# A change to a kernel

A Trainium2 kernel in raw Bass. Each change is traced through the code before it is run; then its result is given, and at the end why.

## The inputs

From the reference program:

~~~python
D_MODEL = 1024
BATCH = 1
SEQ = 1024
DEPTH = 2
N_MIXERS = 2
EPS = 1e-6
ROPE_THETA = 500000.0
GM_CHUNK = 128
GM_WIDTH = 2 * D_MODEL
GM_GROUPS = 8
GM_GROUP_DIM = GM_WIDTH // GM_GROUPS
N_HEADS = 8
HEAD_DIM = D_MODEL // N_HEADS
N_KV_HEADS = 2
ROT_DIM = HEAD_DIM // 4
IDX_HEADS = 8
IDX_DIM = 64
IDX_ROT_DIM = IDX_DIM // 4
TOPK_MAX = 256
Q_BLOCK = 128
B_IN_SIZES = (N_HEADS * HEAD_DIM, N_KV_HEADS * HEAD_DIM, N_KV_HEADS * HEAD_DIM,
              IDX_HEADS * IDX_DIM, IDX_DIM, IDX_HEADS)
B_IN_DIM = sum(B_IN_SIZES)
N_EXPERT_GROUPS = 4
EXPERTS_PER_GROUP = 8
N_EXPERTS = N_EXPERT_GROUPS * EXPERTS_PER_GROUP
EXPERT_TOP_K = 2
D_EXPERT = D_MODEL // 2
MOE_BLOCK = 128
PLE_DIM = 256
N_A_LAYERS = (DEPTH + 1) // 2
N_B_LAYERS = DEPTH // 2
kernel_name = 'hybrid_gmlp_dsa_hmoe'
_drawn_inputs = setup_inputs
def setup_inputs(seed: int = 0) -> dict:
    key = jax.random.key(seed)
    ks = jax.random.split(key, 24)
    f32 = jnp.float32
    def normal(k, shape, fan_in):
        return jax.random.normal(k, shape, f32) * fan_in ** -0.5
    def gain(k, shape, s=0.05):
        return 1.0 + s * jax.random.normal(k, shape, f32)
    positions = (jax.random.randint(ks[2], (BATCH, 1), 0, 1024, dtype=jnp.int32)
                 + jnp.arange(SEQ, dtype=jnp.int32)[None, :])
    return {
        'x': jax.random.normal(ks[0], (BATCH, SEQ, D_MODEL), f32),
        'p': jax.random.normal(ks[1], (DEPTH, BATCH, SEQ, PLE_DIM), f32),
        'positions': positions,
        'mix_norm': gain(ks[3], (DEPTH, D_MODEL)),
        'a_w_in': normal(ks[4], (N_A_LAYERS, D_MODEL, 2 * GM_WIDTH), D_MODEL),
        'a_v_gain': gain(ks[5], (N_A_LAYERS, GM_WIDTH)),
        'a_w_s': normal(ks[6], (N_A_LAYERS, GM_GROUPS, GM_CHUNK, GM_CHUNK), GM_CHUNK),
        'a_b_s': gain(ks[7], (N_A_LAYERS, GM_GROUPS, GM_CHUNK), 0.1),
        'a_w_out': normal(ks[8], (N_A_LAYERS, GM_WIDTH, D_MODEL), GM_WIDTH),
        'b_w_in': normal(ks[9], (N_B_LAYERS, D_MODEL, B_IN_DIM), D_MODEL),
        'b_w_out': normal(ks[10], (N_B_LAYERS, N_HEADS * HEAD_DIM, D_MODEL), N_HEADS * HEAD_DIM),
        'ffn_norm': gain(ks[11], (DEPTH, D_MODEL)),
        'moe_w_group': normal(ks[12], (DEPTH, D_MODEL, N_EXPERT_GROUPS), D_MODEL),
        'moe_b_group': 0.01 * jax.random.normal(ks[13], (DEPTH, N_EXPERT_GROUPS), f32),
        'moe_w_expert': normal(ks[14], (DEPTH, D_MODEL, N_EXPERTS), D_MODEL),
        'moe_b_expert': 0.01 * jax.random.normal(ks[15], (DEPTH, N_EXPERTS), f32),
        'moe_w1': normal(ks[16], (DEPTH, N_EXPERTS, D_MODEL, D_EXPERT), D_MODEL),
        'moe_w3': normal(ks[17], (DEPTH, N_EXPERTS, D_MODEL, D_EXPERT), D_MODEL),
        'moe_w2': normal(ks[18], (DEPTH, N_EXPERTS, D_EXPERT, D_MODEL), D_EXPERT),
        'ple_norm': gain(ks[19], (DEPTH, D_MODEL)),
        'ple_w_gate': normal(ks[20], (DEPTH, D_MODEL, D_MODEL), D_MODEL),
        'ple_w_proj': normal(ks[21], (DEPTH, PLE_DIM, D_MODEL), PLE_DIM),
        'final_norm': gain(ks[22], (D_MODEL,)),
    }
def setup_inputs(seed=0):
    import zlib
    import numpy as np
    out = dict(_drawn_inputs(seed))
    spreads = {}
    factors = {'moe_b_group': 4.568, 'moe_b_expert': 3.202, 'ple_norm': 3.195}
    for name, (base, spread) in spreads.items():
        noise = np.random.default_rng([zlib.crc32(name.encode()), seed]).standard_normal(out[name].shape)
        drawn = base * np.exp(spread * noise) if base else spread * noise
        out[name] = __import__('jax').numpy.asarray(drawn.astype(out[name].dtype))
    for name, factor in factors.items():
        out[name] = (out[name] * factor).astype(out[name].dtype)
    return out
~~~

## The kernel

This version passes the check below. Parts that the changes do not touch are left out, as marked.

~~~python
from contextlib import ExitStack
import numpy as np
import concourse.bass as bass
from concourse import mybir
F32 = mybir.dt.float32
F32R = mybir.dt.float32r
BF16 = mybir.dt.bfloat16
I32 = mybir.dt.int32
ALU = mybir.AluOpType
ACT = mybir.ActivationFunctionType
AX = mybir.AxisListType
ds = bass.ds
P = 128
D = 1024
S = 1024
NT = S // P
KD = D // P
EPS = 1e-6
NEG = -1.0e30
BANK = 512
GM_WIDTH, GM_GROUPS, GM_GROUP_DIM = 2048, 8, 256
N_HEADS, HEAD_DIM, N_KV = 8, 128, 2
ROT, IDX_HEADS, IDX_DIM, IDX_ROT = 32, 8, 64, 16
TOPK = 256
B_IN = N_HEADS * HEAD_DIM + 2 * N_KV * HEAD_DIM + IDX_HEADS * IDX_DIM + IDX_DIM + IDX_HEADS
# ... lines 26 to 44 left out
M_CAUSAL = P
# ... lines 46 to 63 left out
        self.nc, self.ctx = nc, ctx
# ... lines 65 to 68 left out
def stage_tools(core, name):
    nc, ctx = core.nc, ExitStack()
    sems = []
    def clear():
        nc.clear_and_free_semaphores(sems)
        nc.all_engine_barrier(sem_only=True)
    ctx.callback(clear)
    def sb(n, shape, dt=F32):
        return ctx.enter_context(nc.sbuf_tensor(f"{name}_{n}", shape, dt))
    def ps(n, shape, dt=F32):
        return ctx.enter_context(nc.psum_tensor(f"{name}_{n}", shape, dt))
    def sem(n):
        sems.append(nc.alloc_semaphore(f"{name}_{n}"))
        return sems[-1]
    return ctx, sb, ps, sem
# ... lines 84 to 87 left out
    ctx, sb, ps, sem = stage_tools(core, "load")
# ... lines 89 to 92 left out
            def _(sp):
                sp.dma_start(core.h[:], x[0].rearrange("(t p) d -> p t d", p=P)).then_inc(loaded, 16)
                sp.dma_start(core.ident[:], cmat_d[:, M_IDENT:M_IDENT + P]).then_inc(loaded, 16)
                sp.dma_start(core.crow[:], crow_d.to_broadcast([P, N_CROW])).then_inc(loaded, 16)
                sp.wait_ge(loaded, 48)
def stage_norm(core, name, gain, xT=None, parts=None, xn_d=None, y_d=None, out_d=None, ahead=()):
    nc, h = core.nc, core.h
    ctx, sb, ps, sem = stage_tools(core, name)
# ... lines 101 to 110 left out
        chain, inv_ready, rstd_ready, xn_ready = (sem(n) for n in ("chain", "inv_ready", "rstd_ready", "xn_ready"))
# ... lines 112 to 118 left out
        dst = xn_d if xn_d is not None else out_d
# ... lines 120 to 152 left out
                def link(ins):
                    links[0] += 1
                    ins.then_inc(chain, 1)
                    dve.wait_ge(chain, links[0])
# ... lines 157 to 207 left out
    ctx, sb, ps, sem = stage_tools(core, "gin")
    NCH = 2 * GM_CHUNKS
    NJ = NCH * NT
    with ctx:
        raw = sb("raw", [P, 2, KD, BANK])
        hi = sb("hi", [P, 2, KD, BANK], F32R)
        lo = sb("lo", [P, 2, KD, BANK], F32R)
# ... lines 215 to 219 left out
        hi_ready, lo_ready, summed, activated, squared = (sem(n) for n in ("hi_ready", "lo_ready", "summed", "activated", "squared"))
        w_r = rows(w_in)
# ... lines 222 to 238 left out
            def _(pe):
                for j in range(NJ):
                    c, t = divmod(j, NT)
                    if j >= 4:
                        pe.wait_ge(activated, j - 3)
                    for k in range(KD):
                        if t == 0:
                            pe.wait_ge(lo_ready, KD * c + k + 1)
                        last = three_passes(nc, pu[:, j % 4], [part[:, k, t * P:(t + 1) * P] for part in x], (hi[:, c % 2, k], lo[:, c % 2, k]), k == 0, k == KD - 1)
                    last.then_inc(summed, 1)
# ... lines 249 to 287 left out
    ctx, sb, ps, sem = stage_tools(core, "gout")
# ... lines 289 to 291 left out
    NJ = 2 * NT
    with ctx:
        raw = sb("raw", [P, KH, D])
        hi = sb("hi", [P, KH, D], F32R)
        lo = sb("lo", [P, KH, D], F32R)
# ... lines 297 to 300 left out
        upto = sb("upto", [P, P])
# ... lines 302 to 304 left out
        zT = [sb(f"zT_{n}", [P, KH, P], F32R) for n in ("hi", "lo")]
# ... lines 306 to 311 left out
        chain, inv_ready, rv_ready, ws_turned, ws_kept = (sem(n) for n in ("chain", "inv_ready", "rv_ready", "ws_turned", "ws_kept"))
# ... lines 313 to 359 left out
                def turn(j):
                    pe.wait_ge(z_ready, HG * (j + 1))
                    for n in range(2):
                        if j:
                            pe.wait_ge(zlo_ready, 2 * (j - 1) + n + 1)
                        for c in range(4):
                            last = nc.tensor.transpose(pz[:, n, c * P:(c + 1) * P], u[:, j % 2, (4 * n + c) * P:(4 * n + c + 1) * P], core.ident[:])
                        last.then_inc(z_turned, 1)
# ... lines 368 to 422 left out
                def link(ins):
                    links[0] += 1
                    ins.then_inc(chain, 1)
                    dve.wait_ge(chain, links[0])
# ... lines 427 to 483 left out
        self.ctx = ctx = ExitStack()
# ... lines 485 to 501 left out
    ctx, sb, ps, sem = stage_tools(core, name)
# ... lines 503 to 506 left out
        add = sb("add", [P, 2, BANK])
        pt = ps("pt", [P, 2, BANK])
        pg = ps("pg", [P, 2, BANK])
        pp = ps("pp", [P, 2, BANK])
# ... lines 511 to 550 left out
            def _(dve):
                for j in range(2 * NT):
                    t, half = divmod(j, 2)
                    cols = slice(half * BANK, (half + 1) * BANK)
                    dve.wait_ge(g_act, j + 1)
                    dve.wait_ge(p_sum, j + 1)
                    if j >= 2:
                        dve.wait_ge(added, j - 1)
                    nc.vector.tensor_tensor(add[:, half], pp[:, half], gate[:, half], ALU.mult).then_inc(multiplied, 1)
                    dve.wait_ge(multiplied, j + 1)
                    nc.vector.tensor_tensor(h[:, t, cols], h[:, t, cols], add[:, half], ALU.add).then_inc(added, 1)
class RouterWeights:
    def __init__(self, core, name, w_group, b_group, w_expert, b_expert):
        self.ctx = ctx = ExitStack()
        nc = core.nc
        self.w = ctx.enter_context(nc.sbuf_tensor(f"{name}_w", [P, KD, NG + NE], F32))
        self.bias = ctx.enter_context(nc.sbuf_tensor(f"{name}_bias", [P, NG + NE], F32))
        self.loaded = nc.alloc_semaphore(f"{name}_loaded")
# ... lines 569 to 582 left out
    ctx, sb, ps, sem = stage_tools(core, name)
    NL = NG + NE
    with ctx:
        w_b, bias, w_loaded = router.w, router.bias, router.loaded
        lg = sb("lg", [P, NT, NL])
        upto = sb("upto", [P, P])
        before = sb("before", [P, P], BF16)
        ones = sb("ones", [P, P], BF16)
# ... lines 591 to 597 left out
        cnt, ov, c1, c2, c3 = (sb(n, [P, NE]) for n in ("cnt", "ov", "c1", "c2", "c3"))
# ... lines 599 to 607 left out
        upto_in, logits, chain, exp_in, exp_out = (sem(n) for n in ("upto_in", "logits", "chain", "exp_in", "exp_out"))
# ... lines 609 to 612 left out
        def each(col, n):
            return col.unsqueeze(2).to_broadcast([P, NT, n])
        with nc.Block() as block:
            @block.sync
            def _(sp):
                sp.dma_start(upto[:], cmat_d[:, M_UPTO:M_UPTO + P]).then_inc(upto_in, 16)
                ahead(sp)
                sp.wait_ge(scattered, 16 * 2 * NT)
                sp.dma_start(slots[:], slots_d.rearrange("(s b) one -> s (b one)", b=NBC)).then_inc(slots_in, 16)
                sp.wait_ge(slots_in, 16)
            @block.gpsimd
            def _(pool):
                nc.gpsimd.memset(empty[:], NO_ROW).then_inc(pair_ready, 1)
                nc.gpsimd.iota(pair[:].rearrange("p (t c) -> p t c", c=2), [[2 * P, NT], [1, 2]], base=0, channel_multiplier=2).then_inc(pair_ready, 1)
                pool.wait_ge(pair_ready, 2)
                pool.dma_start(slots_d.rearrange("(s b) one -> s (b one)", b=NBC), empty[:]).then_inc(emptied, 16)
                pool.wait_ge(emptied, 16)
                pool.wait_ge(dest_ready, 1)
                for c in range(2 * NT):
                    pool.indirect_dma_start(slots_d, bass.IndirectOffsetOnAxis(ap=dest_i[:, c:c + 1], axis=0), pair[:, c:c + 1], None).then_inc(scattered, 16)
# ... lines 633 to 648 left out
            def _(act):
                act.wait_ge(exp_in, 1)
                nc.scalar.activation(f4b[:], f4a[:], ACT.Exp).then_inc(exp_out, 1)
                act.wait_ge(exp_in, 2)
                nc.scalar.activation(r1[:], m2[:], ACT.Exp).then_inc(exp_out, 1)
# ... lines 654 to 656 left out
                def link(ins):
                    links[0] += 1
                    ins.then_inc(chain, 1)
                    dve.wait_ge(chain, links[0])
# ... lines 661 to 731 left out
class ExpertWeights:
    def __init__(self, core, name, w1, w3, w2):
        self.ctx = ctx = ExitStack()
        nc = core.nc
        self.buffers, self.loaded, self.source = {}, {}, {}
        for n, w, slots, width in (("w1", w1, KD, FE), ("w3", w3, KD, FE), ("w2", w2, KF, D)):
            self.buffers[n] = ctx.enter_context(nc.sbuf_tensor(f"{name}_{n}", [P, 2, slots, width], F32))
            self.loaded[n] = [nc.alloc_semaphore(f"{name}_{n}_in{u}") for u in range(2)]
# ... lines 740 to 750 left out
def stage_experts(core, name, xn_d, y_d, weights, slots, more):
    nc = core.nc
    ctx, sb, ps, sem = stage_tools(core, name)
    with ctx:
# ... lines 755 to 767 left out
        py = ps("py", [P, 2, BANK])
        tables, cleared, passed = sem("tables"), sem("cleared"), sem("passed")
        bound = {}
# ... lines 771 to 774 left out
            loads = {f"{n}_in": weights.loaded[n] if kind == "first" else [sem(f"{kind}_{n}_in")] for n in ("w1", "w3", "w2")}
            return loads | {n: sem(f"{kind}_{n}") for n in names} | {n: [sem(f"{kind}_{n}{u}") for u in range(2 if kind == "first" else 1)] for n in of_buffers}
        first, further = body_semaphores("first"), body_semaphores("further")
# ... lines 778 to 864 left out
        def for_further(eng, step):
            count = eng.value_load(more[0:1, N_MORE:N_MORE + 1], min_val=0, max_val=N_MORE)
# ... lines 867 to 869 left out
        with nc.Block() as block:
            @block.sync
            def _(sp):
                def step(b, u, v):
# ... lines 874 to 889 left out
                count = sp.value_load(more[0:1, N_MORE:N_MORE + 1], min_val=0, max_val=N_MORE)
# ... lines 891 to 900 left out
            def _(pool):
# ... lines 902 to 906 left out
                def step(b, u, v):
# ... lines 908 to 932 left out
            def _(pe):
                def step(b, u, v):
# ... lines 935 to 976 left out
            def _(act):
                def step(b, u, v):
# ... lines 979 to 991 left out
                def more_step(j):
                    act.wait_ge(further["x_turned"], j * 2 + 1)
                    nc.scalar.copy(xgT[:, 0, 0:4], px[:, 0].rearrange("p (k n) -> p k n", n=P)).then_inc(further["xT_act"], 1)
# ... lines 995 to 997 left out
                    nc.scalar.copy(yo[:, 0, 0:BANK], py[:, 0]).then_inc(further["y_act"], 1)
                for_further(act, more_step)
            @block.vector
            def _(dve):
                nc.vector.tensor_scalar(token[:], slots[:], 1, None, ALU.logical_shift_right).then_inc(tables, 1)
                def step(b, u, v):
# ... lines 1004 to 1010 left out
                for b in range(3):
                    step(b, b % 2, b // 2)
                pairs(dve, step, 3, NE - 1)
                step(NE - 1, 1, NE // 2 - 1)
                keep_y_dve(dve, NE - 1, 1, NE // 2 - 1, first)
                for done in first["y_out"]:
                    dve.wait_ge(done, 16 * NE // 2)
                def more_step(j):
# ... lines 1019 to 1022 left out
                    nc.vector.tensor_tensor(gg[:, 0], ph[:, 1], si[:, 0], ALU.mult).then_inc(further["g_ready"], 1)
                    dve.wait_ge(further["g_turned"], j + 1)
                    nc.vector.tensor_copy(gT[:, 0], pt[:].rearrange("p (k n) -> p k n", n=P)).then_inc(further["gT_ready"], 1)
# ... lines 1026 to 1039 stand in the diff
        pos_i = sb("pos_i", [P, NT], I32)
# ... lines 1041 to 1097 stand in the diff
                nc.scalar.activation(sn[:], ang[:], ACT.Sin).then_inc(tables, 1)
# ... lines 1099 to 1105 stand in the diff
                    if c < 2:
                        nc.scalar.copy(qT[:, 4 * c:4 * c + 4, cols], src).then_inc(turned_kept, 1)
                    elif c == 2:
                        nc.scalar.copy(kT[:, :, cols], src[:, 0:2]).then_inc(turned_kept, 1)
                    elif c == 3:
                        nc.scalar.copy(qiT[:, :, cols], src).then_inc(turned_kept, 1)
                    else:
# ... lines 1113 to 1126 stand in the diff
                def link(ins):
                    links[0] += 1
                    ins.then_inc(chain, 1)
                    dve.wait_ge(chain, links[0])
                vec = nc.vector
                dve.wait_ge(pos_in, 16)
# ... lines 1133 to 1141 left out
                dve.sem_inc(angles, 1)
                link(vec.tensor_scalar(s2, a2, np.pi / 2, None, ALU.add))
                link(vec.tensor_scalar(n2, s2, np.pi, None, ALU.is_gt))
                link(vec.scalar_tensor_tensor(s2, n2, -TWO_PI, s2, ALU.mult, ALU.add))
                link(vec.tensor_scalar(s2, s2, PI_MAX, -PI_MAX, ALU.min, ALU.max))
                dve.sem_inc(angles, 1)
                dve.wait_ge(tables, 2)
                def rope(x, heads, dim, half, at, t):
# ... lines 1150 to 1154 left out
                    parts = [b[:, i * n:(i + 1) * n].rearrange("p (h d) -> p h d", d=half) for b in (ta, tb) for i in range(2)]
                    for out, a, b in zip(parts, (x1, x2, x2, x1), (c_b, s_b, c_b, s_b)):
                        ins = vec.tensor_tensor(out, a, b, ALU.mult)
# ... lines 1158 to 1165 stand in the diff
                        rope(row, 4, HEAD_DIM, HQ, 0, t)
                    elif c == 2:
                        rope(row[:, 0:N_KV * HEAD_DIM], N_KV, HEAD_DIM, HQ, 0, t)
                        link(vec.tensor_copy(v[:, t], row[:, N_KV * HEAD_DIM:BANK]))
                    elif c == 3:
                        rope(row, IDX_HEADS, IDX_DIM, HI, HQ, t)
                    else:
                        rope(row[:, 0:IDX_DIM], 1, IDX_DIM, HI, HQ, t)
# ... lines 1174 to 1247 stand in the diff
                def link(ins):
                    links[0] += 1
# ... lines 1250 to 1312 stand in the diff
    GH = N_HEADS // N_KV
    with ctx:
        causal = sb("causal", [P, 2, 2 * P])
        lg = sb("lg", [P, 2, S])
        pr = sb("pr", [P, GH, S])
        prT = sb("prT", [P, 2, GH, P])
        mx, nm, sm, rs = (sb(n, [P, NT * N_HEADS]) for n in ("mx", "nm", "sm", "rs"))
        pq = ps("pq", [P, 2, S])
        pt = ps("pt", [P, 2, BANK])
        po = ps("po", [P, 2, BANK])
        consts, cleared, q_sum, max_ready, nm_ready, exp_ready, rs_ready, p_ready = (sem(n) for n in ("consts", "cleared", "q_sum", "max_ready", "nm_ready", "exp_ready", "rs_ready", "p_ready"))
        p_turned, pT_ready, pv_sum, o_kept = (sem(n) for n in ("p_turned", "pT_ready", "pv_sum", "o_kept"))
        heads = [(b, hd) for b in range(NT) for hd in range(N_HEADS)]
        groups = [(b, g) for b in range(NT) for g in range(N_KV)]
        tiles = [(b, g, i) for b, g in groups for i in range(b + 1)]
        SCALE = HEAD_DIM ** -0.5
        scale = SCALE
        with nc.Block() as block:
            @block.sync
            def _(sp):
                sp.dma_start(causal[:, 0, 0:P], cmat_d[:, M_CAUSAL:M_CAUSAL + P]).then_inc(consts, 16)
                sp.dma_start(causal[:, 1, P:2 * P], cmat_d[:, M_CAUSAL:M_CAUSAL + P]).then_inc(consts, 16)
                sp.wait_ge(consts, 32)
            @block.gpsimd
            def _(pool):
                nc.gpsimd.memset(causal[:, 1, 0:P], 0.0).then_inc(cleared, 1)
            @block.tensor
            def _(pe):
                def logits(n):
                    b, hd = heads[n]
# ... lines 1343 to 1389 left out
            def _(dve):
# ... lines 1391 to 1393 left out
                def finish(hn):
                    b, hd = heads[hn]
# ... lines 1396 to 1420 left out
def stage_attend_out(core, oT, w_out):
    nc, h = core.nc, core.h
    ctx, sb, ps, sem = stage_tools(core, "wo")
    with ctx:
        w_b = sb("w", [P, N_HEADS, D])
        po = ps("po", [P, 4, BANK])
        w_loaded = [sem(f"w_loaded{i}") for i in range(2)]
        summed, added = (sem(n) for n in ("summed", "added"))
        with nc.Block() as block:
            @block.sync
            def _(sp):
                for half in range(2):
                    cols = slice(half * BANK, (half + 1) * BANK)
                    sp.dma_start(w_b[:, :, cols], w_out.rearrange("(k p) d -> p k d", p=P)[:, :, cols]).then_inc(w_loaded[half], 16)
            @block.tensor
            def _(pe):
                for j in range(2 * NT):
                    half, t = divmod(j, NT)
                    if t == 0:
                        pe.wait_ge(w_loaded[half], 16)
                    if j >= 4:
                        pe.wait_ge(added, j - 3)
                    for k in range(N_HEADS):
                        last = nc.tensor.matmul(po[:, j % 4], oT[:, k, t * P:(t + 1) * P], w_b[:, k, half * BANK:(half + 1) * BANK], start=k == 0, stop=k == N_HEADS - 1)
                    last.then_inc(summed, 1)
            @block.vector
            def _(dve):
                for j in range(2 * NT):
                    half, t = divmod(j, NT)
                    cols = slice(half * BANK, (half + 1) * BANK)
                    dve.wait_ge(summed, j + 1)
                    nc.vector.tensor_tensor(h[:, t, cols], po[:, j % 4], h[:, t, cols], ALU.add).then_inc(added, 1)
def build(nc, a, out):
    xn_d = nc.dram_tensor("xn_rows", (S, D), F32, kind="Internal").ap()
# ... lines 1455 to 1457 left out
    cmat_d = a["const_mat"]
    def row(w):
        return w.unsqueeze(0)
    with ExitStack() as ctx:
        core = Core(nc, ctx)
        slots = ctx.enter_context(nc.sbuf_tensor("slots", [P, NBC], I32))
        more = ctx.enter_context(nc.sbuf_tensor("more", [1, N_MORE + 1], I32))
        stage_load(core, a["x"], a["const_row"], cmat_d)
        for i in range(2):
            if i == 0:
                with nc.sbuf_tensor("gm_squares", [P, GM_CHUNKS, NT], F32) as squares:
                    with nc.sbuf_tensor("mix0_hi", [P, KD, S], F32R) as x_hi, nc.sbuf_tensor("mix0_lo", [P, KD, S], F32R) as x_lo:
# ... lines 1470 to 1475 left out
            with experts.ctx:
                router = RouterWeights(core, f"router{i}", a["moe_w_group"][i], row(a["moe_b_group"][i]), a["moe_w_expert"][i], row(a["moe_b_expert"][i]))
                with router.ctx, nc.sbuf_tensor(f"ffn{i}_xT", [P, KD, S], F32) as xT:
                    stage_norm(core, f"ffn{i}", row(a["ffn_norm"][i]), xT=xT, xn_d=xn_d, ahead=(router.load,))
                    stage_route(core, f"route{i}", xT, router, slots_d, cmat_d, slots, more, experts.load_first)
                stage_experts(core, f"exp{i}", xn_d, y_d, experts, slots, more)
            ple = PleWeights(core, f"ple{i}", a["p"][i, 0], a["ple_w_gate"][i], a["ple_w_proj"][i])
            with ple.ctx, nc.sbuf_tensor(f"ple{i}_xT", [P, KD, S], F32) as xT:
                stage_norm(core, f"pn{i}", row(a["ple_norm"][i]), xT=xT, y_d=y_d, ahead=(ple.load,))
                stage_ple(core, f"pe{i}", xT, ple)
        stage_norm(core, "final", row(a["final_norm"]), out_d=out[0])
def attention(core, a, cmat_d, row):
    nc = core.nc
    with ExitStack() as ctx:
# ... lines 1490 to 1507 stand in the diff
    from concourse.bass_utils import run_bass_kernel_spmd as _run
    nc = _bacc.Bacc("TRN2", target_bir_lowering=False, num_devices=1)
# ... lines 1510 to 1517 left out
~~~

## The check

Each version is built for the chip and then run in the instruction-level simulator with its race detector on. The run must end, and the outputs must be finite and agree with the reference within bounds. A version can fail by a data race, a semaphore race, a deadlock, NaN or inf, wrong values, a read of memory that it has not written, or a refusal by the build. The simulator fills memory that was never written with NaN and refuses most reads of bytes that still belong to an earlier tile.

## Change 1, to the kernel above

~~~diff
--- before.py
+++ after.py
@@ -1026,14 +1026,27 @@
                     dve.wait_ge(further["y_sum"], j + 1)
                     nc.vector.tensor_copy(yo[:, 0, BANK:D], py[:, 1]).then_inc(further["y_dve"], 1)
                 for_further(dve, more_step)
-def stage_project(core, xT, w_in, positions, qT, kT, v, qiT, kiT, wi):
+PICK = TOPK // P
+LENS = [(b + 1) * P for b in range(NT)]
+AT = [sum(LENS[PICK:b]) for b in range(NT)]
+N_SCORES = sum(LENS[PICK:])
+NPB = NT - PICK
+LEAST_NORMAL = 2.0 ** -126
+ON_ACT = (NT - 2, NT - 1)
+def stage_project_search(core, xT, w_in, positions, qT, kT, v, scores, equal, found, sign, cmat_d):
     nc, crow = core.nc, core.crow
     ctx, sb, ps, sem = stage_tools(core, "proj")
-    NCH = 5
-    LAST = B_IN - (NCH - 1) * BANK
+    ORDER = (3, 4, 0, 1, 2)
+    LAST = B_IN - 4 * BANK
     HQ, HI = ROT // 2, IDX_ROT // 2
     NF = HQ + HI
+    NJ = len(ORDER) * NT
+    SEARCH = 2 * NT
+    BITS = 31
     with ctx:
+        qiT = sb("qiT", [P, IDX_HEADS // 2, S])
+        kiT = sb("kiT", [P, S])
+        wi = sb("wi", [P, NT, IDX_HEADS])
         w_b = sb("w", [P, 2, KD, BANK])
         nat = sb("nat", [P, 3, BANK])
         ta, tb = sb("ta", [P, P]), sb("tb", [P, P])
@@ -1041,57 +1054,81 @@
         pos = sb("pos", [P, NT])
         ang, turns, shifted = sb("ang", [P, NT, NF]), sb("turns", [P, NT, NF]), sb("shifted", [P, NT, NF])
         sn, cs = sb("sin", [P, NT, NF]), sb("cos", [P, NT, NF])
+        rel = sb("rel", [P, 2, BANK])
+        causal = sb("causal", [P, P])
+        cnt, least, enough, keep, minus, cand_up = (sb(n, [P, NPB]) for n in ("cnt", "least", "enough", "keep", "minus", "cand_up"))
+        cand, bit = (sb(n, [P, NPB], I32) for n in ("cand", "bit"))
         pp = ps("pp", [P, 2, BANK])
         pt = ps("pt", [P, 2, BANK])
+        pi = ps("pi", [P, 3, BANK])
         w_loaded = [sem(f"w_loaded{i}") for i in range(2)]
-        pos_in, chain, angles, tables = (sem(n) for n in ("pos_in", "chain", "angles", "tables"))
+        pos_in, causal_in, chain, angles, tables = (sem(n) for n in ("pos_in", "causal_in", "chain", "angles", "tables"))
         summed, kept, roped, turned, turned_kept = (sem(n) for n in ("summed", "kept", "roped", "turned", "turned_kept"))
+        i_sum, rel_ready, rel_used, cand_ready, act_counted = (sem(n) for n in ("i_sum", "rel_ready", "rel_used", "cand_ready", "act_counted"))
         w_r = rows(w_in)
-        NJ = NCH * NT
+        jobs = [(b, hd, c) for b in range(PICK, NT) for c in range(0, LENS[b], BANK) for hd in range(IDX_HEADS)]
         TWO_PI = 2.0 * np.pi
         PI_A = 6.28125
         PI_B = float(np.round((TWO_PI - PI_A) * 2.0 ** 19) / 2.0 ** 19)
         PI_C = TWO_PI - PI_A - PI_B
         WHOLE = 1.5 * 2.0 ** 23
         PI_MAX = 3.1415925
+        def width(j):
+            return LAST if ORDER[j // NT] == 4 else BANK
+        def bits_beside(j):
+            q, n = j - SEARCH, NJ - SEARCH
+            return range(q * BITS // n, (q + 1) * BITS // n)
+        def each(i):
+            b = PICK + i
+            return scores[:, AT[b]:AT[b] + LENS[b]]
+        def marks(i):
+            b = PICK + i
+            return equal[:, AT[b]:AT[b] + LENS[b]]
+        by_act = [b - PICK for b in ON_ACT]
+        by_dve = [i for i in range(NPB) if i not in by_act]
+        first_act = by_act[0]
         with nc.Block() as block:
             @block.sync
             def _(sp):
                 sp.dma_start(pos_i[:], positions[0].rearrange("(t p) -> p t", p=P), allow_slow_non_contiguous=True).then_inc(pos_in, 16)
-                for c in range(NCH):
-                    if c >= 2:
-                        sp.wait_ge(summed, NT * (c - 1))
-                    n = BANK if c < NCH - 1 else LAST
-                    sp.dma_start(w_b[:, c % 2, :, 0:n], w_r[:, :, c * BANK:c * BANK + n]).then_inc(w_loaded[c % 2], 16)
+                for i, c in enumerate(ORDER):
+                    if i >= 2:
+                        sp.wait_ge(summed, NT * (i - 1))
+                    n = width(i * NT)
+                    sp.dma_start(w_b[:, i % 2, :, 0:n], w_r[:, :, c * BANK:c * BANK + n]).then_inc(w_loaded[i % 2], 16)
+                sp.dma_start(causal[:], cmat_d[:, M_CAUSAL:M_CAUSAL + P]).then_inc(causal_in, 16)
             @block.tensor
             def _(pe):
                 def turn(j):
-                    c, t = divmod(j, NT)
-                    if c == 2:
-                        n_turns = 2
-                    elif c == 4:
-                        n_turns = 1
-                    else:
-                        n_turns = 4
+                    n_turns = {2: 2, 4: 1}.get(ORDER[j // NT], 4)
                     pe.wait_ge(roped, j + 1)
                     if j >= 2:
                         pe.wait_ge(turned_kept, j - 1)
                     for i in range(n_turns):
                         last = nc.tensor.transpose(pt[:, j % 2, i * P:(i + 1) * P], nat[:, j % 3, i * P:(i + 1) * P], core.ident[:])
                     last.then_inc(turned, 1)
+                def index_products():
+                    pe.wait_ge(turned_kept, SEARCH)
+                    for m, (b, hd, c) in enumerate(jobs):
+                        n = min(BANK, LENS[b] - c)
+                        half = slice(64 * (hd % 2), 64 * (hd % 2) + 64)
+                        if m >= 3:
+                            pe.wait_ge(rel_ready, m - 2)
+                        nc.tensor.matmul(pi[:, m % 3, 0:n], qiT[half, hd // 2, b * P:(b + 1) * P], kiT[half, c:c + n], start=True, stop=True).then_inc(i_sum, 1)
                 for j in range(NJ + 1):
                     if j < NJ:
-                        c, t = divmod(j, NT)
-                        n = BANK if c < NCH - 1 else LAST
+                        i, t = divmod(j, NT)
                         if t == 0:
-                            pe.wait_ge(w_loaded[c % 2], 16 * (c // 2 + 1))
+                            pe.wait_ge(w_loaded[i % 2], 16 * (i // 2 + 1))
                         if j >= 2:
                             pe.wait_ge(kept, j - 1)
                         for k in range(KD):
-                            last = nc.tensor.matmul(pp[:, j % 2, 0:n], xT[:, k, t * P:(t + 1) * P], w_b[:, c % 2, k, 0:n], start=k == 0, stop=k == KD - 1)
+                            last = nc.tensor.matmul(pp[:, j % 2, 0:width(j)], xT[:, k, t * P:(t + 1) * P], w_b[:, i % 2, k, 0:width(j)], start=k == 0, stop=k == KD - 1)
                         last.then_inc(summed, 1)
                     if j:
                         turn(j - 1)
+                    if j == SEARCH:
+                        index_products()
             @block.scalar
             def _(act):
                 act.wait_ge(angles, 1)
@@ -1099,7 +1136,7 @@
                 act.wait_ge(angles, 2)
                 nc.scalar.activation(cs[:], shifted[:], ACT.Sin).then_inc(tables, 1)
                 def keep_turned(j):
-                    c, t = divmod(j, NT)
+                    c, t = ORDER[j // NT], j % NT
                     act.wait_ge(turned, j + 1)
                     cols = slice(t * P, (t + 1) * P)
                     src = pt[:, j % 2].rearrange("p (k n) -> p k n", n=P)
@@ -1113,14 +1150,24 @@
                         nc.scalar.copy(kiT[:, cols], src[:, 0]).then_inc(turned_kept, 1)
                 for j in range(NJ + 1):
                     if j < NJ:
-                        c, t = divmod(j, NT)
-                        n = BANK if c < NCH - 1 else LAST
                         act.wait_ge(summed, j + 1)
                         if j >= 3:
                             act.wait_ge(turned, j - 2)
-                        nc.scalar.copy(nat[:, j % 3, 0:n], pp[:, j % 2, 0:n]).then_inc(kept, 1)
+                        nc.scalar.copy(nat[:, j % 3, 0:width(j)], pp[:, j % 2, 0:width(j)]).then_inc(kept, 1)
                     if j:
                         keep_turned(j - 1)
+                    if j == SEARCH:
+                        for m, (b, hd, c) in enumerate(jobs):
+                            n = min(BANK, LENS[b] - c)
+                            act.wait_ge(i_sum, m + 1)
+                            if m >= 2:
+                                act.wait_ge(rel_used, m - 1)
+                            nc.scalar.activation(rel[:, m % 2, 0:n], pi[:, m % 3, 0:n], ACT.Relu).then_inc(rel_ready, 1)
+                    if SEARCH <= j < NJ:
+                        for step in bits_beside(j):
+                            act.wait_ge(cand_ready, step + 1)
+                            for i in by_act:
+                                nc.scalar.activation(marks(i), each(i), ACT.Sign, bias=minus[:, i:i + 1], accum_out=cnt[:, i:i + 1]).then_inc(act_counted, 1)
             @block.vector
             def _(dve):
                 links = [0]
@@ -1158,8 +1205,8 @@
                     link(ins)
                     vec.tensor_tensor(x1, parts[0], parts[1], ALU.subtract)
                     link(vec.tensor_tensor(x2, parts[2], parts[3], ALU.add))
-                for j in range(NJ):
-                    c, t = divmod(j, NT)
+                def rope_job(j):
+                    c, t = ORDER[j // NT], j % NT
                     dve.wait_ge(kept, j + 1)
                     row = nat[:, j % 3]
                     if c < 2:
@@ -1174,74 +1221,133 @@
                         link(vec.tensor_scalar(wi[:, t], row[:, IDX_DIM:LAST], (IDX_HEADS * IDX_DIM) ** -0.5, None, ALU.mult))
                         link(vec.tensor_copy(row[:, IDX_DIM:2 * IDX_DIM], row[:, 0:IDX_DIM]))
                     dve.sem_inc(roped, 1)
-PICK = TOPK // P
-LENS = [(b + 1) * P for b in range(NT)]
-AT = [sum(LENS[PICK:b]) for b in range(NT)]
-N_SCORES = sum(LENS[PICK:])
-NPB = NT - PICK
-def stage_pick(core, qiT, kiT, wi, scores, bias, cmat_d):
+                for j in range(SEARCH):
+                    rope_job(j)
+                for m, (b, hd, c) in enumerate(jobs):
+                    n = min(BANK, LENS[b] - c)
+                    dve.wait_ge(rel_ready, m + 1)
+                    dst = scores[:, AT[b] + c:AT[b] + c + n]
+                    w = wi[:, b, hd:hd + 1]
+                    if hd == 0:
+                        vec.tensor_scalar(dst, rel[:, m % 2, 0:n], w, None, ALU.mult).then_inc(rel_used, 1)
+                    else:
+                        vec.scalar_tensor_tensor(dst, rel[:, m % 2, 0:n], w, dst, ALU.mult, ALU.add).then_inc(rel_used, 1)
+                    dve.wait_ge(rel_used, m + 1)
+                dve.wait_ge(causal_in, 16)
+                for b in range(PICK, NT):
+                    own = scores[:, AT[b] + b * P:AT[b] + LENS[b]]
+                    link(vec.tensor_tensor(own, own, causal[:], ALU.add))
+                def count(i, bound, out):
+                    return vec.tensor_scalar(marks(i), each(i), bound, 0.0, ALU.is_ge, ALU.add, accum_out=out)
+                for i in range(NPB):
+                    ins = count(i, 0.0, cnt[:, i:i + 1])
+                link(ins)
+                link(vec.tensor_scalar(sign[:], cnt[:], float(TOPK), None, ALU.is_ge))
+                for i in range(NPB):
+                    other = float(LENS[PICK + i] - TOPK + 1)
+                    ins = vec.tensor_scalar(least[:, i:i + 1], sign[:, i:i + 1], TOPK - other, other, ALU.mult, ALU.add)
+                link(ins)
+                link(vec.tensor_scalar(sign[:], sign[:], 2.0, -1.0, ALU.mult, ALU.add))
+                vec.tensor_copy(enough[:], least[:])
+                link(vec.memset(found[:], 0))
+                for i in by_act:
+                    ins = vec.tensor_scalar(enough[:, i:i + 1], least[:, i:i + 1], 2.0, -float(LENS[PICK + i]), ALU.mult, ALU.add)
+                link(ins)
+                for i in range(NPB):
+                    ins = vec.tensor_scalar(each(i), each(i), sign[:, i:i + 1], None, ALU.mult)
+                link(ins)
+                def propose(step):
+                    link(vec.tensor_scalar(cand[:], found[:], 1 << (BITS - 1 - step), None, ALU.bitwise_or))
+                    link(vec.tensor_scalar(minus[:], cand[:].bitcast(F32), -1.0, None, ALU.mult))
+                    dve.sem_inc(cand_ready, 1)
+                def judge(step):
+                    for i in by_dve:
+                        ins = count(i, cand[:, i:i + 1].bitcast(F32), cnt[:, i:i + 1])
+                    link(ins)
+                    dve.wait_ge(act_counted, len(by_act) * (step + 1))
+                    link(vec.tensor_tensor(keep[:], cnt[:], enough[:], ALU.is_ge))
+                    link(vec.tensor_scalar(bit[:], keep[:], float(1 << (BITS - 1 - step)), None, ALU.mult))
+                    link(vec.tensor_tensor(found[:], found[:], bit[:], ALU.bitwise_or))
+                for j in range(SEARCH, NJ):
+                    for n, step in enumerate(bits_beside(j)):
+                        propose(step)
+                        if n == 0:
+                            rope_job(j)
+                        judge(step)
+                own = slice(first_act, NPB)
+                link(vec.tensor_scalar(minus[:, own], found[:, own].bitcast(F32), 0.75 * 2.0 ** -23, None, ALU.mult))
+                link(vec.tensor_tensor(cand_up[:, own], found[:, own].bitcast(F32), minus[:, own], ALU.add))
+                for i in by_act:
+                    ins = count(i, cand_up[:, i:i + 1], cnt[:, i:i + 1])
+                link(ins)
+                link(vec.tensor_tensor(keep[:, own], cnt[:, own], least[:, own], ALU.is_ge))
+                link(vec.tensor_tensor(cand_up[:, own], cand_up[:, own], keep[:, own], ALU.mult))
+                number = found[:].bitcast(F32)
+                link(vec.tensor_tensor(number[:, own], number[:, own], cand_up[:, own], ALU.max))
+                link(vec.tensor_scalar(keep[:], number, LEAST_NORMAL, None, ALU.is_ge))
+                link(vec.tensor_tensor(number, number, keep[:], ALU.mult))
+def stage_ties(core, scores, equal, found, sign, cmat_d):
     nc = core.nc
-    ctx, sb, ps, sem = stage_tools(core, "pick")
+    ctx, sb, ps, sem = stage_tools(core, "ties")
     with ctx:
-        rel = sb("rel", [P, 3, BANK])
-        causal = sb("causal", [P, P])
         upto_f = sb("upto_f", [P, S])
         upto = sb("upto", [P, S], BF16)
-        ones = sb("ones", [P, P], BF16)
         identb = sb("identb", [P, P], BF16)
-        cnt, least, sign, keep, above, need = (sb(n, [P, NPB]) for n in ("cnt", "least", "sign", "keep", "above", "need"))
-        found, cand, bit = (sb(n, [P, NPB], I32) for n in ("found", "cand", "bit"))
-        top = sb("top", [P, NPB])
-        equal = sb("equal", [P, N_SCORES], BF16)
-        eqT = sb("eqT", [P, 2, P], BF16)
-        pi = ps("pi", [P, 3, BANK])
-        pe_t = ps("pe_t", [P, 2, 2 * BANK], BF16)
-        pre = ps("pre", [P, 2, BANK])
-        consts, i_sum, rel_ready, rel_used, chain, scored = (sem(n) for n in ("consts", "i_sum", "rel_ready", "rel_used", "chain", "scored"))
-        equal_ready, eq_turned, eqT_kept, counted, tie_done = (sem(n) for n in ("equal_ready", "eq_turned", "eqT_kept", "counted", "tie_done"))
-        jobs = [(b, hd, c) for b in range(PICK, NT) for c in range(0, LENS[b], BANK) for hd in range(IDX_HEADS)]
+        above, need, top = (sb(n, [P, NPB]) for n in ("above", "need", "top"))
+        own_sign = sb("own_sign", [P, N_SCORES])
+        picked = sb("picked", [P, 2, S])
+        eqT = sb("eqT", [P, 3, P], BF16)
+        pe_t = ps("pe_t", [P, 3, 2 * BANK], BF16)
+        pre = ps("pre", [P, 2, 2, BANK])
+        consts, chain, consts_ready, equal_ready, turned_sign, scaled = (sem(n) for n in ("consts", "chain", "consts_ready", "equal_ready", "turned_sign", "scaled"))
+        eq_turned, eqT_kept, counted, tie_done = (sem(n) for n in ("eq_turned", "eqT_kept", "counted", "tie_done"))
+        tiles = [(b, i) for b in range(PICK, NT) for i in range(b + 1)]
+        def each(x, i):
+            return x[:, AT[PICK + i]:AT[PICK + i] + LENS[PICK + i]]
         with nc.Block() as block:
             @block.sync
             def _(sp):
-                sp.dma_start(causal[:], cmat_d[:, M_CAUSAL:M_CAUSAL + P]).then_inc(consts, 16)
                 sp.dma_start(upto_f[:], cmat_d[:, M_UPTO:M_UPTO + S]).then_inc(consts, 16)
-                sp.wait_ge(consts, 32)
+                sp.wait_ge(consts, 16)
             @block.tensor
             def _(pe):
-                for j, (b, hd, c) in enumerate(jobs):
-                    n = min(BANK, LENS[b] - c)
-                    half = slice(64 * (hd % 2), 64 * (hd % 2) + 64)
-                    if j >= 3:
-                        pe.wait_ge(rel_ready, j - 2)
-                    nc.tensor.matmul(pi[:, j % 3, 0:n], qiT[half, hd // 2, b * P:(b + 1) * P], kiT[half, c:c + n], start=True, stop=True).then_inc(i_sum, 1)
-                pe.wait_ge(equal_ready, 1)
-                m = 0
-                for b in range(PICK, NT):
-                    if b > PICK:
-                        pe.wait_ge(tie_done, b - PICK)
-                    for i in range(b + 1):
-                        if m >= 2:
-                            pe.wait_ge(eqT_kept, m - 1)
-                        nc.tensor.transpose(pe_t[:, m % 2, 0:P], equal[:, AT[b] + i * P:AT[b] + (i + 1) * P], identb[:]).then_inc(eq_turned, 1)
-                        pe.wait_ge(eqT_kept, m + 1)
-                        for bank in range(2):
-                            lo, hi = max(i * P, bank * BANK), min(LENS[b], (bank + 1) * BANK)
-                            if lo < hi:
-                                last = nc.tensor.matmul(pre[:, bank, lo - bank * BANK:hi - bank * BANK], eqT[:, m % 2], upto[:, lo - i * P:hi - i * P],
-                                                        start=i == 0, stop=i == min(b, 4 * bank + 3))
-                        m += 1
+                pe.wait_ge(consts_ready, 1)
+                def turn(m):
+                    b, i = tiles[m]
+                    pe.wait_ge(equal_ready, b - PICK + 1)
+                    if m >= 3:
+                        pe.wait_ge(eqT_kept, m - 2)
+                    nc.tensor.transpose(pe_t[:, m % 3, 0:P], equal[:, AT[b] + i * P:AT[b] + (i + 1) * P], identb[:]).then_inc(eq_turned, 1)
+                turn(0)
+                turn(1)
+                for m, (b, i) in enumerate(tiles):
+                    if m + 2 < len(tiles):
+                        turn(m + 2)
+                    n = b - PICK
+                    if i == 0 and n >= 2:
+                        pe.wait_ge(tie_done, n - 1)
+                    pe.wait_ge(eqT_kept, m + 1)
+                    for bank in range(2):
+                        first, end = max(i * P, bank * BANK), min(LENS[b], (bank + 1) * BANK)
+                        if first < end:
+                            last = nc.tensor.matmul(pre[:, n % 2, bank, first - bank * BANK:end - bank * BANK], eqT[:, m % 3], upto[:, first - i * P:end - i * P],
+                                                    start=i == 0, stop=i == min(b, 4 * bank + 3))
                     last.then_inc(counted, 1)
             @block.scalar
             def _(act):
-                for j, (b, hd, c) in enumerate(jobs):
-                    n = min(BANK, LENS[b] - c)
-                    act.wait_ge(i_sum, j + 1)
-                    if j >= 3:
-                        act.wait_ge(rel_used, j - 2)
-                    nc.scalar.activation(rel[:, j % 3, 0:n], pi[:, j % 3, 0:n], ACT.Relu).then_inc(rel_ready, 1)
-                for m in range(sum(b + 1 for b in range(PICK, NT))):
+                for i in range(NPB):
+                    nc.scalar.activation(each(own_sign, i), each(scores, i), ACT.Copy, scale=sign[:, i:i + 1]).then_inc(turned_sign, 1)
+                for m in range(len(tiles)):
                     act.wait_ge(eq_turned, m + 1)
-                    nc.scalar.copy(eqT[:, m % 2], pe_t[:, m % 2, 0:P]).then_inc(eqT_kept, 1)
+                    if m >= 3:
+                        act.wait_ge(counted, m - 2)
+                    nc.scalar.copy(eqT[:, m % 3], pe_t[:, m % 3, 0:P]).then_inc(eqT_kept, 1)
+            @block.gpsimd
+            def _(pool):
+                for i in range(NPB):
+                    pool.wait_ge(tie_done, i + 1)
+                    nc.gpsimd.tensor_scalar(each(scores, i), each(scores, i), -NEG, None, ALU.mult).then_inc(scaled, 1)
+                pool.wait_ge(scaled, NPB)
             @block.vector
             def _(dve):
                 links = [0]
@@ -1250,63 +1356,26 @@
                     ins.then_inc(chain, 1)
                     dve.wait_ge(chain, links[0])
                 vec = nc.vector
-                dve.wait_ge(consts, 32)
-                link(vec.tensor_copy(upto[:], upto_f[:]))
+                number = found[:].bitcast(F32)
                 link(vec.tensor_copy(identb[:], core.ident[:]))
-                for j, (b, hd, c) in enumerate(jobs):
-                    n = min(BANK, LENS[b] - c)
-                    dve.wait_ge(rel_ready, j + 1)
-                    dst = scores[:, AT[b] + c:AT[b] + c + n]
-                    w = wi[:, b, hd:hd + 1]
-                    if hd == 0:
-                        vec.tensor_scalar(dst, rel[:, j % 3, 0:n], w, None, ALU.mult).then_inc(rel_used, 1)
-                    else:
-                        vec.scalar_tensor_tensor(dst, rel[:, j % 3, 0:n], w, dst, ALU.mult, ALU.add).then_inc(rel_used, 1)
-                    dve.wait_ge(rel_used, j + 1)
-                for b in range(PICK, NT):
-                    own = scores[:, AT[b] + b * P:AT[b] + LENS[b]]
-                    link(vec.tensor_tensor(own, own, causal[:], ALU.add))
-                def each(i):
-                    b = PICK + i
-                    return scores[:, AT[b]:AT[b] + LENS[b]]
-                def count(i, op, bound, out):
-                    return vec.tensor_scalar(equal[:, AT[PICK + i]:AT[PICK + i] + LENS[PICK + i]], each(i), bound, 0.0, op, ALU.add, accum_out=out)
+                dve.wait_ge(consts, 16)
+                vec.tensor_copy(upto[:], upto_f[:]).then_inc(consts_ready, 1)
                 for i in range(NPB):
-                    link(count(i, ALU.is_ge, 0.0, cnt[:, i:i + 1]))
-                link(vec.tensor_scalar(sign[:], cnt[:], float(TOPK), None, ALU.is_ge))
+                    vec.tensor_scalar(each(equal, i), each(scores, i), number[:, i:i + 1], None, ALU.is_equal).then_inc(equal_ready, 1)
+                link(vec.tensor_tensor(top[:], number, sign[:], ALU.mult))
+                dve.wait_ge(equal_ready, NPB)
                 for i in range(NPB):
-                    other = float(LENS[PICK + i] - TOPK + 1)
-                    link(vec.tensor_scalar(least[:, i:i + 1], sign[:, i:i + 1], TOPK - other, other, ALU.mult, ALU.add))
-                link(vec.tensor_scalar(sign[:], sign[:], 2.0, -1.0, ALU.mult, ALU.add))
-                for i in range(NPB):
-                    link(vec.tensor_scalar(each(i), each(i), sign[:, i:i + 1], None, ALU.mult))
-                link(vec.memset(found[:], 0))
-                for n in range(30, -1, -1):
-                    link(vec.tensor_scalar(cand[:], found[:], 1 << n, None, ALU.bitwise_or))
-                    for i in range(NPB):
-                        ins = count(i, ALU.is_ge, cand[:, i:i + 1].bitcast(F32), cnt[:, i:i + 1])
-                    link(ins)
-                    link(vec.tensor_tensor(keep[:], cnt[:], least[:], ALU.is_ge))
-                    link(vec.tensor_scalar(bit[:], keep[:], float(1 << n), None, ALU.mult))
-                    link(vec.tensor_tensor(found[:], found[:], bit[:], ALU.bitwise_or))
-                link(vec.tensor_tensor(top[:], found[:].bitcast(F32), sign[:], ALU.mult))
-                for i in range(NPB):
-                    link(vec.tensor_scalar(each(i), each(i), sign[:, i:i + 1], None, ALU.mult))
-                for i in range(NPB):
-                    b = PICK + i
-                    link(count(i, ALU.is_gt, top[:, i:i + 1], above[:, i:i + 1]))
-                    link(vec.tensor_scalar(equal[:, AT[b]:AT[b] + LENS[b]], each(i), top[:, i:i + 1], None, ALU.is_equal))
-                dve.sem_inc(equal_ready, 1)
+                    dve.wait_ge(turned_sign, i + 1)
+                    ins = vec.tensor_scalar(each(scores, i), each(own_sign, i), top[:, i:i + 1], 0.0, ALU.is_gt, ALU.add, accum_out=above[:, i:i + 1])
+                link(ins)
                 link(vec.tensor_scalar(need[:], above[:], -1.0, float(TOPK), ALU.mult, ALU.add))
                 for i in range(NPB):
                     b = PICK + i
-                    dve.wait_ge(counted, i + 1)
+                    dve.wait_ge(counted, sum(LENS[PICK:b + 1]) // P)
                     n = LENS[b]
-                    out = bias[:, AT[b]:AT[b] + n]
-                    link(vec.scalar_tensor_tensor(out, pre[:].rearrange("p a b -> p (a b)")[:, 0:n], need[:, i:i + 1], equal[:, AT[b]:AT[b] + n], ALU.is_le, ALU.mult))
-                    dve.sem_inc(tie_done, 1)
-                    link(vec.scalar_tensor_tensor(out, each(i), top[:, i:i + 1], out, ALU.is_gt, ALU.add))
-                    link(vec.tensor_scalar(out, out, -1.0, -NEG, ALU.add, ALU.mult))
+                    prefix = pre[:, i % 2].rearrange("p a b -> p (a b)")[:, 0:n]
+                    link(vec.scalar_tensor_tensor(picked[:, i % 2, 0:n], prefix, need[:, i:i + 1], each(equal, i), ALU.is_le, ALU.mult))
+                    vec.scalar_tensor_tensor(each(scores, i), picked[:, i % 2, 0:n], -1.0, each(scores, i), ALU.add, ALU.add).then_inc(tie_done, 1)
 def stage_attend(core, qT, kT, v, bias, oT, cmat_d):
     nc = core.nc
     ctx, sb, ps, sem = stage_tools(core, "att")
@@ -1490,18 +1559,15 @@
         def sb(n, shape, dt=F32):
             return ctx.enter_context(nc.sbuf_tensor(f"at_{n}", shape, dt))
         qT, kT, v = sb("qT", [P, N_HEADS, S]), sb("kT", [P, N_KV, S]), sb("v", [P, NT, N_KV * HEAD_DIM])
-        bias = sb("bias", [P, N_SCORES])
-        with ExitStack() as inner:
-            qiT = inner.enter_context(nc.sbuf_tensor("at_qiT", [P, IDX_HEADS // 2, S], F32))
-            kiT = inner.enter_context(nc.sbuf_tensor("at_kiT", [P, S], F32))
-            wi = inner.enter_context(nc.sbuf_tensor("at_wi", [P, NT, IDX_HEADS], F32))
+        scores = sb("scores", [P, N_SCORES])
+        found, sign = sb("found", [P, NPB], I32), sb("sign", [P, NPB])
+        with nc.sbuf_tensor("at_equal", [P, N_SCORES], BF16) as equal:
             with nc.sbuf_tensor("at_xT", [P, KD, S], F32) as xT:
                 stage_norm(core, "mix1", row(a["mix_norm"][1]), xT=xT)
-                stage_project(core, xT, a["b_w_in"][0], a["positions"], qT, kT, v, qiT, kiT, wi)
-            with nc.sbuf_tensor("at_scores", [P, N_SCORES], F32) as scores:
-                stage_pick(core, qiT, kiT, wi, scores, bias, cmat_d)
+                stage_project_search(core, xT, a["b_w_in"][0], a["positions"], qT, kT, v, scores, equal, found, sign, cmat_d)
+            stage_ties(core, scores, equal, found, sign, cmat_d)
         oT = sb("oT", [P, N_HEADS, S])
-        stage_attend(core, qT, kT, v, bias, oT, cmat_d)
+        stage_attend(core, qT, kT, v, scores, oT, cmat_d)
         stage_attend_out(core, oT, a["b_w_out"][0])
 def kernel(**inputs):
     import concourse.bacc as _bacc
~~~

### Trace

**Step 1. The diff in order.**
- Hunk 1: `stage_pick` is split. Scoring and search move into `stage_project_search`. `ORDER = (3, 4, 0, 1, 2)`, `NJ` = 40, `SEARCH` = 16, `BITS` = 31. `qiT`, `kiT` and `wi` become stage-local.
- Hunk 2: adds buffers `rel` (2 slots), `causal`, `cnt` and others, PSUM `pi` (3 banks), semaphores `causal_in`, `i_sum`, `rel_ready`, `rel_used`, `cand_ready`, `act_counted`. SP loads weights in `ORDER`, then `causal`. PE gets `index_products` after j == 16.
- Hunks 3 and 4: ACT uses `width(j)`, does the Relu jobs at j == 16, then the Sign counts.
- Hunks 5 and 6: DVE gets `rope_job`, scoring, the causal add, the search and the ulp correction. `stage_ties` is new: `pe_t` 3 slots, `pre` 2x2 banks, `own_sign`, `picked`, and Pool scaling.
- Hunk 7: DVE part of ties. Hunk 8: allocation in `attention`, with `scores` passed as the bias.

**Step 2. Space.** Bytes per partition in the project stage:
- `xT`, `w`, `qT` and `h` take 4 x 32768 = 131072.
- `kT` and `v` take 16384; `scores` 4224 x 4 = 16896; `equal` 8448.
- `qiT` 16384, `kiT` 4096, `wi` 256, `nat` 6144, `ta`/`tb` 1024.
- The position and angle tables take about 3904, `rel` 4096, `causal` 512, the small columns about 240, `ident` 512.

The sum is 209968, against about 212,800 usable (the Trainium skill, SBUF page, gives about 208 KiB). That leaves about 2,800 bytes for `crow`, `gates`, `slots` and `more`. `N_CROW` and `NBC` are set in lines left out, so this total stays open, though those rows look short. PSUM is 2 + 2 + 3 = 7 banks here and 3 + 4 = 7 in ties, under 8.

**Step 3. Weight ring on SP.** i = 0 and 1 load at once. i = 2 waits for `summed` 8, i = 3 for 16, i = 4 for 24, from `sp.wait_ge(summed, NT * (i - 1))`. Slot i % 2 was last read by chunk i - 2, whose jobs end at exactly those counts. PE waits for 16, 16, 32, 32, 48 on the two semaphores, so overwriting is excluded. After the loop stands `sp.dma_start(causal[:], ...).then_inc(causal_in, 16)`. In SP's program order it is behind the wait for `summed` 24. Which consumer needs it, and when?

**Step 4. Jobs 0 to 16.** PE at j = 15 sums job 15 and turns 14. At j = 16 it waits for `kept` 15, sums job 16 (`summed` 17), turns 15 (needs `roped` 16), then enters `index_products`, which waits for `turned_kept` 16. ACT at j = 16 copies `nat[:, 1]` (`kept` 17), keeps turned 15 (`turned_kept` 16), then enters the Relu jobs. DVE ropes 0 to 15 and then scores. Up to here every wait has a source.

**Step 5. Index jobs.** The widths are 384, 512, 512+128, 512+256, 512+384 and 512+512, which gives 10 column pieces and 80 jobs. PE at m = 3 waits for `rel_ready` 1, so `pi` slot 0 has been read. ACT at m = 2 waits for `rel_used` 1, so `rel` slot 0 has been used. DVE at m waits for `rel_ready` m + 1. The last, m = 79, works in the same way: PE waits for 77, ACT for 78. No race and no cycle. PE leaves `index_products` having issued all 80.

**Step 6. What DVE does next.** After the jobs stands `dve.wait_ge(causal_in, 16)`, before the causal add, before the search and before `rope_job(16)`. By then `roped` is 16.

Can SP reach the causal load? It needs `summed` 24, that is jobs 0 to 23 summed. PE at j = 17 waits for `kept` 16 (met), sums job 17 (`summed` 18), then calls `turn(16)`: `pe.wait_ge(roped, j + 1)` with j = 16, so `roped` 17. The only source is `dve.sem_inc(roped, 1)` at the end of `rope_job(16)`. DVE reaches that only after `propose(0)`, which follows the causal wait.

PE is therefore held with `summed` at 18. ACT is held as well: after the Relu jobs it waits for `cand_ready` 1, which DVE sends in `propose(0)`.

The ring is SP (`summed` 24), PE (`roped` 17), DVE (`causal_in` 16), SP. None of the increments comes from elsewhere: `causal_in` has one source, and the DMA is not issued until the wait before it on the same queue passes. PE runs in program order and cannot reach j = 18. The cycle closes on every schedule.

**Step 7. The search, if it ran.** With n = 24, `bits_beside(16)` is range(0, 1) and `bits_beside(39)` is range(29, 31), and none is empty. `rope_job(j)` comes after `propose` and before `judge`. ACT copies `nat` before its Sign, so those waits match. `minus` is rewritten only after `act_counted` 2(step+1).

Sign sums give 2·gt + eq − len, compared with 2·least − len. A unique threshold T is refused and found one ulp low. The `cand_up` step moves it up with 0.75·2^-23, which rounds to one ulp, and recounts with `is_ge`. The numbers agree.

**Step 8. Ties stage.** `turn(m)` for m >= 3 waits for `eqT_kept` m - 2. ACT reuses `eqT` after `counted` m - 2. `pre[:, n % 2]` is reused after `tie_done` n - 1. DVE waits for `counted` 3, 7, 12, up to 33, which matches the tile sums. The overwrite of `scores` by `is_gt` waits for `turned_sign` and for `equal_ready` 6. picked − 1 + above gives 0 or −1, and Pool times 1e30 gives the bias. Pool touches SBUF only. No fault shows here.

**Step 9. Weighing.** The `crow` and `slots` bytes remain unseen, so a refusal for space is possible but unlikely. The ring of step 6 is certain from printed lines and comes before any output is produced. The expected end is a hang in the project stage: DVE at `causal_in`, PE at `roped` 17, SP at `summed` 24, ACT at `cand_ready` 1.

Verdict before the run: it deadlocks (chance of passing: 2 in 100).

### Result

The version deadlocked.

~~~text
DeadlockException: Deadlock detected!
simulate(): machine quiescent with 21 timeline(s) still parked — deadlock:
  core 0 I-6855: parked on SemWait { wait: SyncWait { sync_type: semaphore, id: 107, ant_name: Some("proj_summed"), wait_mode: sem_ge_imm, wait_value: Some(24), wait_reg: None }, receive_overhead_ns: 0 }
  core 0 I-7251: parked on SemWait { wait: SyncWait { sync_type: semaphore, id: 109, ant_name: Some("proj_roped"), wait_mode: sem_ge_imm, wait_value: Some(17), wait_reg: None }, receive_overhead_ns: 12 }
  core 0 I-7903: parked on SemWait { wait: SyncWait { sync_type: semaphore, id: 115, ant_name: Some("proj_cand_ready"), wait_mode: sem_ge_imm, wait_value: Some(1), wait_reg: None }, receive_overhead_ns: 8 }
  core 0 I-8575: parked on SemWait { wait: SyncWait { sync_type: semaphore, id: 103, ant_name: Some("proj_causal_in"), wait_mode: sem_ge_imm, wait_value: Some(16), wait_reg: None }, receive_overhead_ns: 7 }
[cut]
~~~

## Trying a fix

Step 6 found this ring. The message shows its four waits: I-6855 is SP at `proj_summed` 24, I-7251 is PE at `proj_roped` 17, I-7903 is ACT at `proj_cand_ready` 1, I-8575 is DVE at `proj_causal_in` 16. The `causal` load must be issued before any `summed` wait.

~~~diff
--- before.py
+++ after.py
@@ -1092,4 +1092,5 @@
             def _(sp):
                 sp.dma_start(pos_i[:], positions[0].rearrange("(t p) -> p t", p=P), allow_slow_non_contiguous=True).then_inc(pos_in, 16)
+                sp.dma_start(causal[:], cmat_d[:, M_CAUSAL:M_CAUSAL + P]).then_inc(causal_in, 16)
                 for i, c in enumerate(ORDER):
                     if i >= 2:
@@ -1097,5 +1098,4 @@
                     n = width(i * NT)
                     sp.dma_start(w_b[:, i % 2, :, 0:n], w_r[:, :, c * BANK:c * BANK + n]).then_inc(w_loaded[i % 2], 16)
-                sp.dma_start(causal[:], cmat_d[:, M_CAUSAL:M_CAUSAL + P]).then_inc(causal_in, 16)
             @block.tensor
             def _(pe):
~~~

The `causal` load now waits for nothing, so `causal_in` reaches 16 early, DVE goes on to `propose(0)` and `rope_job(16)`, and `roped` 17 frees PE. The buffer is written once and has its own semaphore, so counts and space stay as they were. The search and the ties stage now run for the first time; the risk is a wrong threshold or a race there, which a recount of their waits does not show. Chance of passing: 88 in 100.

The patched version passed the check.

The run confirms that the ring is gone and that nothing behind it fails in the simulator; the patched version was not run on a chip. The patch cures the fault and gives up no part of the change. "must be issued before any `summed` wait" is too strong: the load only has to precede the wait for 24, since `summed` reaches 18 in the ring, so a place behind the wait for 16 would do too. "its four waits" counts one too many: the ring has three, those of SP, PE and DVE. ACT's wait for `proj_cand_ready` 1 hangs from DVE, and none of the three waits for ACT.

## Why change 1 failed

An engine passes its waits in program order, as the code is written, so a load issued behind a wait inherits that wait, and the order of DMA completion plays no part. Before the change, SP in `stage_pick` issued the `causal` load first, with no wait ahead of it, in a stage that began after the projections had ended.

A chip would hang too. The Trainium skill's page on debugging hangs names an unsatisfiable set of semaphore waits as a cause, and no timing opens this ring. Not run on a chip.

The trace in hindsight. The verdict before the run was right, and step 6 decided it. The recount agrees: 80 jobs, `summed` at 18 when PE stops, 24 jobs from `SEARCH` to `NJ`, last `bits_beside` range(29, 31). Step 2 left the space total open because `N_CROW` and `NBC` are in left-out lines. The failing version was simulated and the patched version passes with the same buffers, so both fit. That pass also supports the search arithmetic of step 7 and the ties ordering of step 8 in the simulator, though it settles nothing about the chip.

To carry over. When a load or the wait of its consumer moves, list the waits that precede the load on its issuing engine and check that none needs, directly or through another engine, progress that comes only after the consumer's wait for that load.
